# A change to a kernel

A Trainium2 kernel in Tile. Each change is traced through the code before it is run; then its result is given, and at the end why.

## The inputs

From the reference program:

~~~python
D_MODEL = 1024
BATCH = 1
SEQ = 256
DEPTH = 2
GRID_W = 64
CTX_LEN = 256
N_EVEN = (DEPTH + 1) // 2
N_ODD = DEPTH // 2
EPS = 1e-6
A_CH = D_MODEL // 2
CONV_K = 31
B_CH = D_MODEL // 2
B_HEADS = 8
B_HD = B_CH // B_HEADS
CHUNK = 128
IN_E = 2 * A_CH + 2 * B_CH
QK_NOPE = 128
QK_ROPE = 64
V_HD = 128
MLA_HEADS = D_MODEL // V_HD
Q_RANK = 384
KV_RANK = 256
IN_O = Q_RANK + KV_RANK + QK_ROPE
ROPE_AXIS = QK_ROPE // 2
ROPE_FREQS = ROPE_AXIS // 2
ROPE_BASE = 10000.0
Q_BLOCK = 128
ATTN_SCALE = (QK_NOPE + QK_ROPE) ** -0.5
D_FF = 2816
N_EXPERTS = 8
TOP_K = 2
D_EXPERT = 3584
kernel_name = 'hybrid_conv_gmlp_mla_moe_dit'
_drawn_inputs = setup_inputs
def setup_inputs(seed: int = 0) -> dict:
    key = jax.random.key(seed)
    ks = iter(jax.random.split(key, 64))
    def nrm(shape, s=1.0):
        return jax.random.normal(next(ks), shape, jnp.float32) * s
    def gain(shape):
        return 1.0 + nrm(shape, 0.02)
    D = D_MODEL
    return {
        'x': nrm((BATCH, SEQ, D)),
        'c': nrm((BATCH, D)),
        'ctx': nrm((BATCH, CTX_LEN, D)),
        'c_ctx': nrm((D,)),
        'w_ada': nrm((DEPTH, D, 6 * D), 0.5 * D ** -0.5),
        'b_ada': nrm((DEPTH, 6 * D), 0.02),
        'norm_g': gain((DEPTH, 2, D)),
        'e_w_in': nrm((N_EVEN, D, IN_E), D ** -0.5),
        'e_conv_w': nrm((N_EVEN, CONV_K, A_CH), CONV_K ** -0.5),
        'e_conv_b': nrm((N_EVEN, A_CH), 0.02),
        'e_ln_a_g': gain((N_EVEN, A_CH)),
        'e_ln_a_b': nrm((N_EVEN, A_CH), 0.02),
        'e_ln_v_g': gain((N_EVEN, B_CH)),
        'e_ln_v_b': nrm((N_EVEN, B_CH), 0.02),
        'e_w_s': nrm((N_EVEN, B_HEADS, CHUNK, CHUNK), CHUNK ** -0.5),
        'e_b_s': gain((N_EVEN, B_HEADS, CHUNK)),
        'e_w_out': nrm((N_EVEN, A_CH + B_CH, D), (A_CH + B_CH) ** -0.5),
        'e_ffn_w1': nrm((N_EVEN, D, D_FF), D ** -0.5),
        'e_ffn_w3': nrm((N_EVEN, D, D_FF), D ** -0.5),
        'e_ffn_w2': nrm((N_EVEN, D_FF, D), D_FF ** -0.5),
        'o_w_in': nrm((N_ODD, D, IN_O), D ** -0.5),
        'o_g_q': gain((N_ODD, Q_RANK)),
        'o_g_kv': gain((N_ODD, KV_RANK)),
        'o_w_uq': nrm((N_ODD, Q_RANK, MLA_HEADS * (QK_NOPE + QK_ROPE)), Q_RANK ** -0.5),
        'o_w_ukv': nrm((N_ODD, KV_RANK, MLA_HEADS * (QK_NOPE + V_HD)), KV_RANK ** -0.5),
        'o_w_o': nrm((N_ODD, MLA_HEADS * V_HD, D), (MLA_HEADS * V_HD) ** -0.5),
        'o_router': nrm((N_ODD, D, N_EXPERTS), D ** -0.5),
        'o_exp_w1': nrm((N_ODD, N_EXPERTS, D, D_EXPERT), D ** -0.5),
        'o_exp_w3': nrm((N_ODD, N_EXPERTS, D, D_EXPERT), D ** -0.5),
        'o_exp_w2': nrm((N_ODD, N_EXPERTS, D_EXPERT, D), D_EXPERT ** -0.5),
        'final_g': gain((D,)),
    }
def setup_inputs(seed=0):
    import zlib
    import numpy as np
    out = dict(_drawn_inputs(seed))
    spreads = {}
    factors = {'ctx': 2.992,
     'norm_g': 3.029,
     'e_conv_b': 8.0,
     'e_ln_a_g': 22.596,
     'e_ln_a_b': 25.029,
     'e_ln_v_g': 8.0,
     'e_ln_v_b': 8.0,
     'e_b_s': 8.0,
     'o_g_q': 8.0,
     'o_g_kv': 8.0,
     'final_g': 19.71}
    for name, (base, spread) in spreads.items():
        noise = np.random.default_rng([zlib.crc32(name.encode()), seed]).standard_normal(out[name].shape)
        drawn = base * np.exp(spread * noise) if base else spread * noise
        out[name] = __import__('jax').numpy.asarray(drawn.astype(out[name].dtype))
    for name, factor in factors.items():
        out[name] = (out[name] * factor).astype(out[name].dtype)
    return out
~~~

## The kernel

This version passes the check below. Parts that the changes do not touch are left out, as marked.

~~~python
from contextlib import ExitStack
import numpy as np
import concourse.bacc as bacc
import concourse.bass as bass
import concourse.tile as tile
from concourse import mybir
from concourse.bass_utils import run_bass_kernel_spmd
from concourse._compat import with_exitstack
F32 = mybir.dt.float32
F32R = mybir.dt.float32r
I32 = mybir.dt.int32
AF = mybir.ActivationFunctionType
ALU = mybir.AluOpType
AX = mybir.AxisListType
PSUM = bass.MemoryType.PSUM
P = 128
D = 1024
KD = D // P
TX = 256
# ... lines 20 to 26 stand in the diff
FF_CUT = (0, 8, 15, 22)
HEADS = 8
ATTN_SCALE = 192 ** -0.5
N_EXP = 8
LATE = 8
ROOM = 2048
ROOMS = 8
MORE = 5
D_EXP = 3584
N_J = D_EXP // 512
# ... lines 37 to 39 left out
for _n, _w in (("cc", 16), ("ng", 64), ("bada", 192), ("cw", 4 * CONV_K), ("cb", 4), ("lag", 4), ("lab", 4),
# ... lines 41 to 46 left out
for _n, _w in (("ident", 128), ("tri", 128), ("iota", 128), ("lt", 64)):
# ... lines 48 to 52 left out
for _n, _w in (("cos", 256), ("sin", 256), ("both", 256), ("fold", 128), ("swap", 128), ("first", 1)):
# ... lines 54 to 56 left out
class Stream:
    def __init__(self, nc, pool, specs, loads_ahead, splits_ahead):
        self.nc, self.pool = nc, pool
        self.specs = specs
        self.loads_ahead, self.splits_ahead = loads_ahead, splits_ahead
        self.raws = {}
        self.order = []
        for s in specs:
            if s[1] not in self.order:
                self.order.append(s[1])
        self.pos = {k: i for i, k in enumerate(self.order)}
        self.last = {}
        for i, s in enumerate(specs):
            self.last[s[1]] = i
        self.src = {s[1]: s[2] for s in specs}
        self.at = {s[0]: i for i, s in enumerate(specs)}
        self.loaded = 0
        self.split = 0
        self.done = {}
        self.extra = None
        self.lent = {}
    def more_room(self, pool, n):
        self.extra, self.n_extra, self.since = pool, n, self.loaded
    def load_to(self, n):
        while self.loaded < min(n, len(self.order)):
            key = self.order[self.loaded]
            src = self.src[key]
            w = src.shape[1]
            pool, bufs = self.pool, ROOMS
            if self.extra and (self.loaded - self.since) % (ROOMS + self.n_extra) < self.n_extra:
                pool, bufs = self.extra, self.n_extra
            raw = pool.tile([P, ROOM], F32, tag="raw", name=f"raw{self.loaded}", bufs=bufs)
            n_dma = 2 if self.loaded in (2, 3) or len(self.order) - self.loaded <= LATE else 1
            for i in range(n_dma):
                c = slice(i * w // n_dma, (i + 1) * w // n_dma)
                self.nc.sync.dma_start(raw[:, c], src[:, c])
            self.raws[key] = raw
            self.loaded += 1
    def split_to(self, n):
        while self.split < min(n, len(self.specs)):
            name, key, _, off, size, exact = self.specs[self.split]
            self.load_to(self.pos[key] + 1)
            raw = self.raws[key][:, off : off + size]
            if exact:
                self.done[name] = raw
            else:
                if name in self.lent:
                    wh, wl = self.lent.pop(name)
                else:
                    wh = self.pool.tile([P, 1024], F32R, tag="wh", name=f"wh{self.split}")
                    wl = self.pool.tile([P, 1024], F32R, tag="wl", name=f"wl{self.split}")
                self.nc.scalar.copy(wh[:, :size], raw)
                self.nc.vector.tensor_sub(wl[:, :size], raw, wh[:, :size].bitcast(F32))
                self.done[name] = (wh, wl)
            if self.last[key] == self.split:
                del self.raws[key]
            self.split += 1
    def get(self, name):
        i = self.at[name]
        self.load_to(self.pos[self.specs[i][1]] + 1 + self.loads_ahead)
        self.split_to(i + 1 + self.splits_ahead)
        return self.done.pop(name)
def weight_order(w):
    specs = []
    def chunk(key, src, parts, exact=False):
        at, n = 0, 0
        while parts:
            piece, size = [], 0
            while parts and size + parts[0][1] <= ROOM:
                piece.append((parts[0][0], size, parts[0][1]))
                size += parts.pop(0)[1]
            for name, off, cols in piece:
                specs.append((name, (key, n), src[:, at : at + size], off, cols, exact))
            at, n = at + size, n + 1
    def ada(l, *cs):
        for c in cs:
            chunk(("ada", l, c), w["ada"][l, c], [(f"ada{l}_{c}_{h}", 2048) for h in range(2)], True)
    ada(0, 0)
    chunk(("win", 0), w["win"][0], [(f"win0{m}", 1024) for m in range(4)])
    ada(0, 1, 2, 3)
    chunk(("win", 1), w["win"][1], [(f"win1{m}", 1024) for m in range(4)])
    ada(0, 4, 5)
# ... lines 139 to 147 stand in the diff
        n = len(specs)
        chunk(("ffn", i), w["f13"][i], [(f"f{h}_{2 * i + f}", 1024) for f in range(2) for h in (1, 3)])
        ffn[2 * i], ffn[2 * i + 1] = specs[n : n + 2], specs[n + 2 : n + 4]
        del specs[n:]
    specs += ffn.pop(0) + ffn.pop(1)
    for t in range(3):
        for f in range(FF_CUT[t], FF_CUT[t + 1]):
            specs += ffn.pop(f, [])
        nk = FF_CUT[t + 1] - FF_CUT[t]
        for g in range(2):
            chunk(("f2", t, g), w[f"f2{t}"][g], [(f"f2_{t}_{4 * g + m}", nk * P) for m in range(4)])
    chunk("owin_kv", w["owkv"], [(f"owkv{m}", 1024) for m in range(3)])
    ada(1, 3, 4, 5)
    chunk("owin_q", w["owq"], [(f"owq{m}", 1024) for m in range(3)])
    ada(1, 6, 7)
    late = []
    for p in range(4):
        chunk(("pair", p), w["opair"][p], [(f"qr{p}", 384), (f"k{p}", 512), (f"qn{p}", 768), (f"v{p}", 512)])
        if p:
            late.append(specs.pop())
            specs += late[p - 2 : p - 1]
            ada(1, 7 + p)
    specs.append(late[2])
    for g in range(2):
        chunk(("wo", g), w["wo"][g], [(f"wo{4 * g + m}", 1024) for m in range(4)])
    ada(1, 11)
    steps = [(e, j) for e in range(N_EXP) for j in range(N_J)]
    def second(e, j):
        chunk(("e2", e, j), w["e2"][e, j], [(f"e2_{e}_{j}_{f}", 1024) for f in range(4)])
    for i, (e, j) in enumerate(steps):
# ... lines 178 to 182 left out
        for h in range(2):
            chunk(("e13", e, j, h), w["e13"][e, j, h], [(f"e13_{e}_{j}_{4 * h + k}", 1024) for k in range(4)])
# ... lines 185 to 187 left out
    second(*steps[-1])
    return specs
@with_exitstack
def trunk(ctx: ExitStack, tc, w, out, taps=None):
# ... lines 192 to 198 stand in the diff
    n_mm = [0]
    def bank(kind="mm"):
        if kind == "mm":
            i = n_mm[0] % 6
            n_mm[0] += 1
            kind = "A" if i < 4 else "B"
        bufs = {"A": 4, "B": 2, "C": 2}[kind]
        return ps.tile([P, 512], F32, tag=kind, bufs=bufs, name=f"bank{kind}")
    def scratch(dtype=F32):
        return tmp.tile([P, T], dtype, tag="tmp", name="scratch")
    def mm3(acc, wh, wl, ah, al, first, last):
        nc.tensor.matmul(acc, wh, ah, start=first, stop=False)
        nc.tensor.matmul(acc, wh, al, start=False, stop=False)
        nc.tensor.matmul(acc, wl, ah, start=False, stop=last)
    def hilo(hi, lo, src):
        nc.scalar.copy(hi, src)
        nc.vector.tensor_sub(lo, src, hi.bitcast(F32))
    def tap(name, ap):
        if name in taps:
            nc.sync.dma_start(taps[name], ap)
    prm = const.tile([P, N_PRM], F32, name="prm")
    nc.sync.dma_start(prm, w["prm"])
    right = ExitStack()
    xp = right.enter_context(tc.tile_pool(name="xp", bufs=1, side="right"))
# ... lines 223 to 229 stand in the diff
    def prm_(n):
        return prm[:, _PRM[n][0] : _PRM[n][0] + _PRM[n][1]]
    def cst_(n):
        return cst[:, _CST[n][0] : _CST[n][0] + _CST[n][1]]
    ident = cst_("ident")
    eps = const.tile([P, 1], F32, name="eps")
    nc.vector.memset(eps, EPS)
    ones = const.tile([P, P], F32, name="ones")
# ... lines 238 to 266 stand in the diff
        return l, c, acc, rows
    def ada_finish(l, c, acc, rows):
        for b in range(4):
            nc.tensor.transpose(acc[:, b * P : (b + 1) * P], rows[:, b * P : (b + 1) * P], ident)
        parts = acc.rearrange("p (b q r) -> p b r q", b=4, q=4)[:, :, :2, :]
        nc.vector.tensor_reduce(out=adaT[:, l, c], in_=parts, axis=AX.X, op=ALU.add)
        nc.vector.tensor_add(adaT[:, l, c], adaT[:, l, c], bada[:, l, c])
        s, c6 = c // 6, c % 6
        if c6 < 4:
            k = slice(2 * c6, 2 * c6 + 2)
            nc.vector.scalar_tensor_tensor(out=gsc[:, l, s, k, :], in0=adaT[:, l, c, 2:4, :], scalar=1.0,
                                           in1=ng[:, l, s, k, :], op0=ALU.add, op1=ALU.mult)
    def ada(l, *chunks):
        last = None
        for c in chunks:
            now = ada_sums(l, c)
            if last:
                ada_finish(*last)
            last = now
        ada_finish(*last)
# ... lines 287 to 289 left out
    class Sum:
        def __init__(self, n):
            self.n, self.acc, self.last = n, None, None
        def square(self, ap):
            if self.acc is None:
                self.acc = small.tile([P, T], F32, tag="sum", name="sum", bufs=2)[:, : self.n]
                nc.scalar.activation(self.acc, ap, AF.Square)
            else:
                if self.last is not None:
                    nc.vector.tensor_add(self.acc, self.acc, self.last)
                self.last = scratch()[:, : self.n]
                nc.scalar.activation(self.last, ap, AF.Square)
        def roots(self, count, then=None):
            nt = self.n // P
            t = bank("C")
            for j, part in enumerate((self.acc, self.last)):
                for i in range(nt):
                    nc.tensor.matmul(t[:, i : i + 1], part[:, i * P : (i + 1) * P], ones[:, 0:1],
                                     start=(i == 0 and j == 0), stop=(i == nt - 1 and j == 1))
            r = small.tile([P, 8], F32, tag="root", name="root")
            nc.scalar.activation(r[:, :nt], t[:, :nt], AF.Sqrt, bias=eps, scale=1.0 / count)
            if then:
                ready_for(then, r)
            nc.vector.reciprocal(r[:, 4 : 4 + nt], r[:, :nt])
            return r[:, 4 : 4 + nt]
        def rstd(self, count, then=None, between=None):
            r = self.roots(count, then)
            if between:
                between()
            out = bank()[:, : self.n]
            for i in range(self.n // P):
                nc.tensor.matmul(out[:, i * P : (i + 1) * P], r[:, i : i + 1].to_broadcast([P, P]), ident,
                                 start=True, stop=True)
            return out
    def outer(names, hi, lo, n_tok=T):
        accs = [bank() for _ in names]
        parts = [ws.get(nm) for nm in names]
        cut = KD - 3
        for k in range(cut):
            for acc, (wh, wl) in zip(accs, parts):
                mm3(acc[:, :n_tok], wh[:, k * P : (k + 1) * P], wl[:, k * P : (k + 1) * P], hi(k), lo(k), k == 0, False)
        for m, (acc, (wh, wl)) in enumerate(zip(accs, parts)):
            for k in range(cut, KD):
                mm3(acc[:, :n_tok], wh[:, k * P : (k + 1) * P], wl[:, k * P : (k + 1) * P], hi(k), lo(k), False, k == KD - 1)
            yield m, acc
    def one(name, hi, lo, n_tok, nk=KD):
        acc = bank()
        wh, wl = ws.get(name)
        for k in range(nk):
# ... lines 339 to 350 stand in the diff
            nc.vector.scalar_tensor_tensor(out=lo[:, c], in0=n[:, c], scalar=shift(l, s, k, r), in1=hi[:, c].bitcast(F32),
                                           op0=ALU.add, op1=ALU.subtract)
    def residual(k, acc, s):
        for r in range(2):
# ... lines 355 to 367 stand in the diff
        return [hq.tile([P, 4, T], F32R, tag="hq", name="hq") for _ in range(4)]
    def operand():
        h = quads()
        return (lambda k: h[k // 4][:, k % 4, :]), (lambda k: h[2 + k // 4][:, k % 4, :])
# ... lines 372 to 377 stand in the diff
        tap_l = mix.tile([P, CONV_K], F32R, name="tap_l")
        half = CONV_K // 2
        nc.gpsimd.memset(pad[:, :, :, :half], 0.0)
        nc.gpsimd.memset(pad[:, :, :, half + TX :], 0.0)
        cv = mix.tile([P, 4, T], F32, name="cv")
        u = mix.tile([P, 4, T], F32, name="u")
        cw = prm_("cw").rearrange("p (m j) -> p m j", m=4)
        hilo(tap_h, tap_l, cw[:, 3, :])
        mean_w = mix.tile([P, P], F32, name="mean_w")
        nc.gpsimd.memset(mean_w, 1.0 / 512)
        taps_left = []
        def pair(ap):
            return ap.rearrange("p (r t) -> p r t", r=2)
        def tap_step(m, j):
            o, i = pair(cv[:, m, :]), pad[:, m, :, j : j + TX]
            if j == (PE_TAPS if m == 3 else 0):
                nc.vector.tensor_scalar(out=o, in0=i, scalar1=cw[:, m, j : j + 1], scalar2=prm_("cb")[:, m : m + 1],
                                        op0=ALU.mult, op1=ALU.add)
            else:
                nc.vector.scalar_tensor_tensor(out=o, in0=i, scalar=cw[:, m, j : j + 1], in1=o,
                                               op0=ALU.mult, op1=ALU.add)
        def glu(m, val, gate):
            sg = scratch()
            nc.scalar.activation(sg, gate, AF.Sigmoid)
            nc.vector.tensor_mul(pad[:, m, :, half : half + TX], pair(val), pair(sg))
# ... lines 403 to 420 stand in the diff
        got = {}
        accs = [bank() for _ in range(4)]
        parts = []
# ... lines 424 to 443 stand in the diff
            got[m] = one(f"win1{m}", hi, lo, T)
            if m == 0:
                nc.sync.dma_start(ws_t, w["ws"])
                nc.sync.dma_start(bc, w["bc"])
                nc.sync.dma_start(cst[:, P:], w["cst"][:, P:])
            if m % 2:
                glu(2 + m // 2, got[m - 1], got[m])
            fill(6)
        ada(0, 4, 5)
        vacc = [bank() for _ in range(4)]
        for q in range(4):
            wh, wl = ws.get(f"winv{q}")
            for kk in range(2):
                k = 2 * q + kk
                c = slice(kk * 512, (kk + 1) * 512)
                for t in range(4):
                    tk = slice(t * P, (t + 1) * P)
                    nc.tensor.matmul(vacc[t], hi(k)[:, tk], wh[:, c], start=(k == 0), stop=False)
# ... lines 462 to 491 stand in the diff
            for t in range(4):
                for hd in (2 * m, 2 * m + 1):
                    o = 64 * (hd % 2)
                    nc.tensor.matmul(sacc[o : o + 64, t * P : (t + 1) * P], vs[t][:, hd * 64 : (hd + 1) * 64],
                                     ws_t[:, hd, :], start=True, stop=True, tile_position=(0, o))
            s = scratch()
            bb = bc[:, 2, m * P : (m + 1) * P].unsqueeze(1).to_broadcast([P, 4, P])
# ... lines 499 to 512 stand in the diff
                nc.vector.tensor_add(cv[:, 3, :], cv[:, 3, :], acc3)
            nc.tensor.matmul(mean, mean_w, cv[:, m, :], start=(m == 0), stop=(m == 3))
        var = Sum(T)
# ... lines 516 to 541 stand in the diff
    hi, lo = operand()
    modulated(0, rstd, 0, 1, hi(0), lo(0))
    ada_finish(*due[0])
    due.append(ada_sums(1, 2))
    modulated(1, rstd, 0, 1, hi(1), lo(1))
    ada_finish(*due[1])
    for k in range(2, KD):
        modulated(k, rstd, 0, 1, hi(k), lo(k))
    ada_finish(*due[2])
    with tc.tile_pool(name="ffn", bufs=1, side="right", reuse_waits="tile") as fp:
        gh = fp.tile([P, 8, T], F32R, name="gh")
        gl = fp.tile([P, 8, T], F32R, name="gl")
        def act(i, a1, a3):
            s = scratch()
            nc.scalar.activation(s, a1, AF.Silu)
            g = scratch()
            nc.vector.tensor_mul(g, s, a3)
            hilo(gh[:, i, :], gl[:, i, :], g)
            return s
        st = Sum(T)
        for t in range(3):
            f0, f1 = FF_CUT[t], FF_CUT[t + 1]
            f = f0
            if t == 0:
                got = []
                for m, acc in outer(["f1_0", "f3_0", "f1_1", "f3_1"], hi, lo):
                    got.append(acc)
# ... lines 569 to 583 left out
    due = [ada_sums(1, 3)]
    rstd = st.rstd(D, None, lambda: due.append(ada_sums(1, 4, "mm")))
    hi, lo = operand()
# ... lines 587 to 596 left out
    lp = right.enter_context(tc.tile_pool(name="lp", bufs=1, side="right", reuse_waits="tile"))
# ... lines 598 to 607 left out
    with tc.tile_pool(name="latent", bufs=1, side="left", reuse_waits="tile") as lt:
# ... lines 609 to 611 left out
        for m, acc in outer([f"owkv{m}" for m in range(3)], hi, lo):
# ... lines 613 to 634 left out
        due = [ada_sums(1, 6)]
# ... lines 636 to 644 left out
    op = left.enter_context(tc.tile_pool(name="heads", bufs=1, side="left", reuse_waits="tile"))
    att = ExitStack()
    late = att.enter_context(tc.tile_pool(name="late", bufs=2, side="left", reuse_waits="tile"))
    ap = att.enter_context(tc.tile_pool(name="att", bufs=2, side="left", reuse_waits="tile"))
    o_h = op.tile([P, HEADS, TX], F32R, name="o_h")
    o_l = op.tile([P, HEADS, TX], F32R, name="o_l")
    def project(p):
        wh, wl = ws.get(f"qr{p}")
        turn = bank()
# ... lines 654 to 658 left out
        wh, wl = ws.get(f"k{p}")
# ... lines 660 to 676 left out
        wh, wl = ws.get(f"qn{p}")
        acc = bank()
# ... lines 679 to 712 left out
    def values(p):
        wh, wl = ws.get(f"v{p}")
# ... lines 715 to 729 left out
    def attend(p, probs, v_h, v_l):
        for b in range(2):
            pt_h = late.tile([P, 4, TX], F32R, tag="pt_h", name="pt_h")
            pt_l = late.tile([P, 4, TX], F32R, tag="pt_l", name="pt_l")
            for qt in range(2):
                tp = bank("C")
                for t in range(4):
                    nc.tensor.transpose(tp[:, t * P : (t + 1) * P], probs[2 * b + qt][:, t * P : (t + 1) * P], ident)
                c = slice(qt * P, (qt + 1) * P)
                hilo(pt_h[:, :, c], pt_l[:, :, c], tp.rearrange("p (t q) -> p t q", t=4))
            if b == 0 and p < 3:
                extra = ada_sums(1, 8 + p, "mm")
            acc = bank()[:, :TX]
            hd = slice(b * P, (b + 1) * P)
            for t in range(4):
                mm3(acc, v_h[:, t, hd], v_l[:, t, hd], pt_h[:, t, :], pt_l[:, t, :], t == 0, t == 3)
            hilo(o_h[:, 2 * p + b, :], o_l[:, 2 * p + b, :], acc)
        if p < 3:
            ada_finish(*extra)
# ... lines 749 to 755 left out
        if p:
            v = values(p)
        o = attend(p, probs, *v)
    att.close()
    right.close()
    more = right.enter_context(tc.tile_pool(name="more", bufs=1, side="right", reuse_waits="tile"))
    ws.more_room(more, MORE)
    def third():
        return more.tile([P, 2, D], F32R, tag="xe", name="xe", bufs=1)
    early = third()
    ws.lent["e13_0_0_3"] = early[:, 0, :], early[:, 1, :]
    rt = prm_("rt").rearrange("p (k e) -> p k e", k=KD)
    route = ExitStack()
    rp = route.enter_context(tc.tile_pool(name="route", bufs=1, side="right", reuse_waits="tile"))
    acc = bank("C")
    for k in range(KD):
        nc.tensor.matmul(acc[:N_EXP, :1], rt[:, k, :], shift(1, 1, k, 0), start=(k == 0), stop=(k == KD - 1))
    col = rp.tile([N_EXP, 1], F32, name="col")
    nc.vector.tensor_copy(col, acc[:N_EXP, :1])
    nc.tensor.matmul(acc[:, :N_EXP], col.to_broadcast([N_EXP, P]), ident[:N_EXP, :N_EXP], start=True, stop=True)
# ... lines 776 to 780 left out
    raw_lg = bank("C")
    st = Sum(TX)
    ready_for(AF.Sqrt, o)
    def logits(k):
        for t in range(2):
            nc.tensor.matmul(raw_lg[:, t * 8 : t * 8 + 8], x1[:, k, t * P : (t + 1) * P], rtg[:, k, :],
                             start=(k == 0 and t == 0), stop=(k == KD - 1 and t == 1))
    for m in range(KD):
        acc = one(f"wo{m}", lambda k: o_h[:, k, :], lambda k: o_l[:, k, :], TX)
        if m == KD - 1:
            ws.split_to(ws.at["e13_0_0_3"] + 1)
        nc.vector.scalar_tensor_tensor(out=x1[:, m, :], in0=acc[:, :TX], scalar=gated(1, 0, m, 0),
                                       in1=x1[:, m, :], op0=ALU.mult, op1=ALU.add)
        st.square(x1[:, m, :])
        nc.scalar.activation(xg[:, m, :], x1[:, m, :], AF.Copy, scale=gain(1, 1, m, 0))
        if 0 < m <= 7:
            logits(m - 1)
    tap("att", x1)
    left.close()
    mo = left.enter_context(tc.tile_pool(name="moe", bufs=1, side="left", reuse_waits="tile"))
    tok_h = mo.tile([P, 2, D], F32R, name="tok_h")
    tok_l = mo.tile([P, 2, D], F32R, name="tok_l")
# ... lines 803 to 808 left out
    turned_x = [[bank() for _ in range(2)] for _ in range(2)]
    def turn_x(k):
        for t in range(2):
            nc.tensor.transpose(turned_x[t][k // 4][:, k % 4 * P : (k % 4 + 1) * P], xg[:, k, t * P : (t + 1) * P], ident)
    in_order = ExitStack()
    in_order.enter_context(tc.manual_schedule(engines={mybir.EngineType.PE, mybir.EngineType.Activation, mybir.EngineType.DVE}))
    for k in range(0, 4):
        turn_x(k)
    r = st.roots(D)
    for k in range(7, 8):
        logits(k)
    for t in range(2):
        nc.vector.scalar_tensor_tensor(out=lg[:, t, :], in0=raw_lg[:, t * 8 : t * 8 + 8], scalar=r[:, t : t + 1], in1=base,
                                       op0=ALU.mult, op1=ALU.add)
# ... lines 823 to 863 left out
            r = small.tile([P, 8], F32, tag="root", name="root")
# ... lines 865 to 883 left out
        acc = bank("C")
# ... lines 885 to 894 left out
    with tc.tile_pool(name="exp", bufs=2, side="right", reuse_waits="tile") as ep:
# ... lines 896 to 899 left out
            return ep.tile([P, 2, D], F32R, tag="xe", name="xe", bufs=2) if n_slots[0] % 3 else third()
        def hots(p):
            G = ep.tile([P, 2, 2, CAP], F32R, tag="G", name="G", bufs=1)
# ... lines 903 to 906 left out
        def gather(p):
            xe = [slots().rearrange("p h (k s) -> p h k s", k=KD) for _ in range(2)]
# ... lines 909 to 920 left out
        def spread(p):
            G, tp = Gs.pop(p), bank("C")
# ... lines 923 to 939 left out
        ws.splits_ahead = 3
# ... lines 941 to 960 left out
        def up(e, j):
            xe = xes[e]
            a1, a3 = ps.tile([P, 512], F32, tag="A", bufs=4, name="a1"), ps.tile([P, 512], F32, tag="A", bufs=4, name="a3")
            for k in range(KD):
                wh, wl = ws.get(f"e13_{e}_{j}_{k}")
# ... lines 966 to 978 left out
        def turn(g, last=False):
            tp = bank("C")
# ... lines 981 to 990 left out
        def down(e, j, t_h, t_l, fs=range(4)):
            if j == 0:
                ys[e] = [ps.tile([P, 512], F32, tag="B", bufs=2, name="yb") for _ in range(2)]
            yb = ys[e]
            for f in fs:
                wh, wl = ws.get(f"e2_{e}_{j}_{f}")
                first, last = j == 0 and f == 0, j == N_J - 1 and f == 3
# ... lines 998 to 1081 left out
        def overflow():
            G = ep.tile([P, 2, 2, CAP], F32R, tag="G", name="G", bufs=1)[:, 0].bitcast(F32)
# ... lines 1084 to 1086 left out
            xe, y = room[:, 0, :].rearrange("p (k s) -> p k s", k=KD), room[:, 1, :]
            def places(e, first):
                tp = bank("C")
# ... lines 1090 to 1098 left out
            for e in range(N_EXP):
# ... lines 1100 to 1112 left out
                for j in range(N_J):
                    a1, a3 = bank("A"), bank("A")
                    for k in range(KD):
                        if k % 2 == 0:
                            raw = wp.tile([P, ROOM], F32, tag="raw", name="raw", bufs=ROOMS)
# ... lines 1118 to 1125 left out
                    tp = bank("C")
# ... lines 1127 to 1129 left out
                    for f in range(4):
                        if f % 2 == 0:
                            raw = wp.tile([P, ROOM], F32, tag="raw", name="raw", bufs=ROOMS)
# ... lines 1133 to 1180 left out
def _tiles(wt, cols):
    wt = wt[:, cols] if cols is not None else wt
# ... lines 1183 to 1187 left out
def layouts(x, c, ctx, c_ctx, w_ada, b_ada, norm_g, e_w_in, e_conv_w, e_conv_b, e_ln_a_g, e_ln_a_b, e_ln_v_g, e_ln_v_b,
# ... lines 1189 to 1221 left out
    for t in range(3):
        wt = e_ffn_w2[0][FF_CUT[t] * P : FF_CUT[t + 1] * P]
# ... lines 1224 to 1257 left out
~~~

## The check

Each version is built for the chip and then run in the instruction-level simulator with its race detector on. The run must end, and the outputs must be finite and agree with the reference within bounds. A version can fail by a data race, a semaphore race, a deadlock, NaN or inf, wrong values, a read of memory that it has not written, or a refusal by the build. The simulator fills memory that was never written with NaN and refuses most reads of bytes that still belong to an earlier tile. Tile gives a tile its slot at its first write; tiles of one tag take their slots in the order in which the code first writes them, while other ready work may be reordered; a deadlock over slots is found when the kernel is built.

## Change 1, to the kernel above

~~~diff
--- before.py
+++ after.py
@@ -20,7 +20,7 @@
 T = 512
 EPS = 1e-6
 CONV_K = 31
-PE_TAPS = 16
+PE_TAPS = 14
 PADW = TX + CONV_K - 1
 GRID_W = 64
 N_FF = 22
@@ -139,9 +139,10 @@
     chunk("winv", w["win"][2], [(f"winv{q}", 1024) for q in range(4)])
     ada(0, 6, 7)
     chunk("winu", w["win"][3], [(f"winu{m}", 1024) for m in range(4)])
-    ada(0, 8, 9, 10, 11)
     for h in range(2):
         chunk(("wout", h), w["wout"][h], [(f"wout{h}{q}", 1024) for q in range(4)])
+        if h == 0:
+            ada(0, 8, 9, 10, 11)
     ada(1, 0, 1, 2)
     ffn = {}
     for i in range(N_FF // 2):
@@ -192,7 +193,7 @@
     nc = tc.nc
     taps = taps or {}
     const = ctx.enter_context(tc.tile_pool(name="const", bufs=1))
-    wp = ctx.enter_context(tc.tile_pool(name="wp", bufs=4))
+    wp = ctx.enter_context(tc.tile_pool(name="wp", bufs=3))
     ps = ctx.enter_context(tc.tile_pool(name="ps", bufs=1, space=PSUM))
     tmp = ctx.enter_context(tc.tile_pool(name="tmp", bufs=6))
     small = ctx.enter_context(tc.tile_pool(name="small", bufs=2))
@@ -223,7 +224,7 @@
     xT = xp.tile([P, KD, T], F32, name="xT")
     cst = const.tile([P, N_CST], F32, name="cst")
     nc.sync.dma_start(cst[:, :P], w["cst"][:, :P])
-    ws = Stream(nc, wp, weight_order(w), 7, 1)
+    ws = Stream(nc, wp, weight_order(w), 7, 0)
     for i in range(4):
         nc.sync.dma_start(xT[:, 2 * i : 2 * i + 2, :], w["x"][:, 2 * i : 2 * i + 2, :])
     ws.load_to(8)
@@ -238,29 +239,31 @@
     nc.vector.memset(ones, 1.0)
     cs = const.tile([P, KD, 32], F32, name="cs")
     nc.vector.memset(cs, 0.0)
+    idle = const.tile([P, 1], F32, name="idle")
+    def ready_for(func, after):
+        nc.scalar.activation(idle, after[:, 0:1], func, bias=eps, scale=0.0)
+    ready_for(AF.Silu, eps)
     nc.scalar.activation(cs[:, :, :2], prm_("cc").rearrange("p (k m) -> p k m", k=KD), AF.Silu)
     adaT = const.tile([P, 2, 12, 4, 2], F32, name="adaT")
     gsc = const.tile([P, 2, 2, KD, 2], F32, name="gsc")
     ng = prm_("ng").rearrange("p (l s k r) -> p l s k r", l=2, s=2, k=KD)
     bada = prm_("bada").rearrange("p (l c b r) -> p l c b r", l=2, c=12, b=4)
-    idle = const.tile([P, 1], F32, name="idle")
     def shift(l, s, k, r):
         return adaT[:, l, 6 * s + k // 2, k % 2, r : r + 1]
     def gain(l, s, k, r):
         return gsc[:, l, s, k, r : r + 1]
     def gated(l, s, k, r):
         return adaT[:, l, 6 * s + 4 + k // 4, k % 4, r : r + 1]
-    def ready_for(func, after):
-        nc.scalar.activation(idle, after[:, 0:1], func, bias=eps, scale=0.0)
     def ada_sums(l, c, kind="C", rows=True):
-        wt = [ws.get(f"ada{l}_{c}_{h}").rearrange("p (k n) -> p k n", k=4) for h in range(2)]
         acc = bank(kind)
-        for i in range(2):
-            for q in range(4):
-                k = 2 * q + i
-                nc.tensor.matmul(acc[32 * q : 32 * q + 32, :], cs[:, k, :], wt[k // 4][:, k % 4, :],
-                                 start=(i == 0), stop=(i == 1), tile_position=(0, 32 * q))
+        for h in range(2):
+            ada_half(l, c, h, acc)
         return ada_rows(l, c, acc) if rows else (l, c, acc)
+    def ada_half(l, c, h, acc):
+        wt = ws.get(f"ada{l}_{c}_{h}").rearrange("p (k n) -> p k n", k=4)
+        for q in range(4):
+            nc.tensor.matmul(acc[32 * q : 32 * q + 32, :], cs[:, 4 * h + q, :], wt[:, q, :],
+                             start=(h == 0), stop=(h == 1), tile_position=(0, 32 * q))
     def ada_rows(l, c, acc):
         rows = scratch()
         nc.scalar.copy(rows, acc)
@@ -339,12 +342,16 @@
             mm3(acc[:, :n_tok], wh[:, k * P : (k + 1) * P], wl[:, k * P : (k + 1) * P], hi(k), lo(k), k == 0, k == nk - 1)
         return acc
     x1 = const.tile([P, KD, TX], F32, name="x1")
-    def modulated(k, rstd, l, s, hi, lo):
+    def modulated(k, rstd, l, s, hi, lo, between=None):
         n = scratch()
         for r in range(2):
             c = slice(r * TX, (r + 1) * TX)
             nc.vector.scalar_tensor_tensor(out=n[:, c], in0=xT[:, k, c], scalar=gain(l, s, k, r), in1=rstd[:, c],
                                            op0=ALU.mult, op1=ALU.mult)
+        if between:
+            between()
+        for r in range(2):
+            c = slice(r * TX, (r + 1) * TX)
             nc.scalar.activation(hi[:, c], n[:, c], AF.Identity, bias=shift(l, s, k, r))
         for r in range(2):
             c = slice(r * TX, (r + 1) * TX)
@@ -355,13 +362,25 @@
             c = slice(r * TX, (r + 1) * TX)
             nc.vector.scalar_tensor_tensor(out=xT[:, k, c], in0=acc[:, c], scalar=gated(0, s, k, r),
                                            in1=xT[:, k, c], op0=ALU.mult, op1=ALU.add)
+    start = ExitStack()
+    start.enter_context(tc.manual_schedule(engines={mybir.EngineType.PE, mybir.EngineType.Activation, mybir.EngineType.DVE}))
+    ready_for(AF.Sqrt, cs[:, 0, :])
+    def warm(n, by=ones):
+        for _ in range(n):
+            nc.tensor.matmul(bank("B")[:, : by.shape[1]], ones, by, start=True, stop=True)
+    warm(13)
     st = Sum(T)
     for k in range(KD):
         st.square(xT[:, k, :])
-    for k in range(KD):
-        nc.tensor.matmul(bank("C"), ones, xT[:, k, :], start=True, stop=True)
-    rstd = st.rstd(D)
-    ada(0, 0)
+        if k in (0, 1, 4, 5, 6):
+            warm(1, xT[:, k, :])
+    acc = bank("C")
+    rstd = st.rstd(D, None, lambda: ada_half(0, 0, 0, acc))
+    warm(1, xT[:, 0, :])
+    ada_half(0, 0, 1, acc)
+    warm(2)
+    ada_finish(*ada_rows(0, 0, acc))
+    warm(1, xT[:, 0, :])
     left = ExitStack()
     hq = left.enter_context(tc.tile_pool(name="hq", bufs=4, side="left", reuse_waits="tile"))
     def quads():
@@ -372,6 +391,8 @@
     hi, lo = operand()
     with tc.tile_pool(name="mix", bufs=1, side="right", reuse_waits="tile") as mix:
         ws_t = mix.tile([P, 8, P], F32, name="ws_t")
+        pad_h = mix.tile([P, 2, PADW], F32R, name="pad_h")
+        pad_l = mix.tile([P, 2, PADW], F32R, name="pad_l")
         bc = mix.tile([P, 3, 512], F32, name="bc")
         pad = mix.tile([P, 4, 2, PADW], F32, name="pad")
         tap_h = mix.tile([P, CONV_K], F32R, name="tap_h")
@@ -403,18 +424,17 @@
             taps_left.extend([lambda j=j: tap_step(m, j) for j in range(PE_TAPS if m == 3 else 0, CONV_K)])
         def conv_products():
             acc = bank()
-            pad_h = mix.tile([P, 2, PADW], F32R, tag="v", name="pad_h", bufs=4)
-            pad_l = mix.tile([P, 2, PADW], F32R, tag="v", name="pad_l", bufs=4)
-            hilo(pad_h, pad_l, pad[:, 3])
             for j in range(PE_TAPS):
                 if j % 2 == 0:
-                    d = mix.tile([P, 2, 2, P], F32R, tag="v", name="d", bufs=4)
-                for i, tp in enumerate((tap_h, tap_l)):
-                    nc.scalar.activation(d[:, j % 2, i, :], ident, AF.Copy, scale=tp[:, j : j + 1].bitcast(F32))
-                mm3(pair(acc), d[:, j % 2, 0, :], d[:, j % 2, 1, :], pad_h[:, :, j : j + TX], pad_l[:, :, j : j + TX],
+                    d = scratch(F32R)
+                    for i in range(4):
+                        if j + i // 2 < PE_TAPS:
+                            tap = (tap_h, tap_l)[i % 2][:, j + i // 2 : j + i // 2 + 1]
+                            nc.scalar.activation(d[:, i * P : (i + 1) * P], ident, AF.Copy, scale=tap.bitcast(F32))
+                c = j % 2 * 2 * P
+                mm3(pair(acc), d[:, c : c + P], d[:, c + P : c + 2 * P], pad_h[:, :, j : j + TX], pad_l[:, :, j : j + TX],
                     j == 0, j == PE_TAPS - 1)
-                fill(1)
-            return acc
+                yield acc
         def fill(n):
             run(taps_left[:n])
             del taps_left[:n]
@@ -424,20 +444,50 @@
         def first(m, k):
             wh, wl = parts[m]
             mm3(accs[m], wh[:, k * P : (k + 1) * P], wl[:, k * P : (k + 1) * P], hi(k), lo(k), k == 0, k == KD - 1)
-        for k in range(KD):
-            if k % 2 == 0:
-                if k:
-                    ada(0, k // 2)
+        lend = u.rearrange("p m t -> p (m t)").bitcast(F32R)
+        ws.lent["win10"] = lend[:, :1024], lend[:, 1024:]
+        for k in range(2):
+            modulated(k, rstd, 0, 0, hi(k), lo(k), lambda: ws.split_to(ws.split + 1))
+            parts.append(ws.get(f"win0{k}"))
+        ws.split_to(ws.split + 2)
+        parts += [ws.get(f"win0{m}") for m in (2, 3)]
+        for m, k in ((0, 0), (1, 0), (0, 1), (1, 1)):
+            first(m, k)
+            warm(2)
+        acc = bank("C")
+        ada_half(0, 1, 0, acc)
+        ada_half(0, 1, 1, acc)
+        adas = ada_rows(0, 1, acc)
+        for k in range(2):
+            first(2, k)
+        ada_finish(*adas)
+        for k in range(2):
+            first(3, k)
+        warm(1, xT[:, 0, :])
+        order = (0, 2, 1, 3)
+        for c in range(1, 4):
+            for k in (2 * c, 2 * c + 1):
                 modulated(k, rstd, 0, 0, hi(k), lo(k))
-                if k == 0:
-                    parts += [ws.get(f"win0{m}") for m in range(4)]
-                modulated(k + 1, rstd, 0, 0, hi(k + 1), lo(k + 1))
-            if 0 < k < 6:
-                for m in range(4):
-                    first(m, k - 1)
-        for m in (0, 2, 1, 3):
-            for k in range(5, KD):
-                first(m, k)
+            if c < 3:
+                acc = bank("C")
+                ada_half(0, c + 1, 0, acc)
+                for m in order[:2]:
+                    first(m, 2 * c)
+                ada_half(0, c + 1, 1, acc)
+                adas = ada_rows(0, c + 1, acc)
+                for m in order[2:]:
+                    first(m, 2 * c)
+                ada_finish(*adas)
+                for m in order:
+                    first(m, 2 * c + 1)
+        ready_for(AF.Sigmoid, hi(KD - 1).bitcast(F32))
+        ws.split_to(ws.split + 1)
+        for pair_ in ((0, 2), (1, 3)):
+            for k in (KD - 2, KD - 1):
+                for m in pair_:
+                    first(m, k)
+        start.close()
+        ws.splits_ahead = 1
         for m in range(2):
             glu(m, accs[m], accs[2 + m])
         for m in range(4):
@@ -462,30 +512,34 @@
                     nc.tensor.matmul(vacc[t], hi(k)[:, tk], wl[:, c], start=False, stop=False)
                     nc.tensor.matmul(vacc[t], lo(k)[:, tk], wh[:, c], start=False, stop=(k == KD - 1))
             fill(6)
+        ws.splits_ahead = 2
         ada(0, 6, 7)
-        vs, stats = [], small.tile([P, 4, 2], F32, tag="vstat", name="vstat", bufs=1)
+        hilo(pad_h, pad_l, pad[:, 3])
+        vs, stats = [], small.tile([P, 4, 4], F32, tag="vstat", name="vstat", bufs=1)
+        total, off, dev, root = (stats[:, i, :] for i in range(4))
         for t in range(4):
             v = mix.tile([P, T], F32, tag="v", name="v", bufs=4)
-            nc.scalar.activation(v, vacc[t], AF.Gelu_apprx_tanh)
-            bn = small.tile([P, 6], F32, tag="bn", name="bn")
-            nc.vector.bn_stats(bn, v)
-            nc.vector.bn_aggr(stats[:, t, :], bn)
+            nc.scalar.activation(v, vacc[t], AF.Gelu_apprx_tanh, accum_out=total[:, t : t + 1])
             vs.append(v)
             fill(2)
-        vr = small.tile([P, 4], F32, tag="vr", name="vr", bufs=1)
-        nc.scalar.activation(vr, stats[:, :, 1], AF.Sqrt, bias=eps)
-        nc.vector.reciprocal(vr, vr)
+        nc.vector.tensor_scalar_mul(off, total, -1.0 / 512)
+        for t in range(4):
+            nc.scalar.activation(scratch(), vs[t], AF.Square, bias=off[:, t : t + 1], accum_out=dev[:, t : t + 1])
+        nc.scalar.activation(root, dev, AF.Sqrt, bias=eps, scale=1.0 / 512)
+        nc.vector.reciprocal(root, root)
+        nc.vector.tensor_mul(off, off, root)
         for t in range(4):
             v = vs[t]
-            nc.vector.tensor_scalar(out=v, in0=v, scalar1=stats[:, t, 0:1], scalar2=vr[:, t : t + 1],
-                                    op0=ALU.subtract, op1=ALU.mult)
+            nc.scalar.activation(v, v, AF.Identity, bias=off[:, t : t + 1], scale=root[:, t : t + 1])
             nc.gpsimd.tensor_mul(v, v, bc[:, 0, :])
             nc.gpsimd.tensor_add(v, v, bc[:, 1, :])
             fill(2)
+        late = ExitStack()
+        late.enter_context(tc.manual_schedule(engines={mybir.EngineType.PE, mybir.EngineType.Activation, mybir.EngineType.DVE}))
         for m in range(4):
             uacc = one(f"winu{m}", hi, lo, T)
+            fill((9, 5, 4, 0)[m])
             nc.scalar.activation(u[:, m, :], uacc, AF.Gelu_apprx_tanh)
-            fill(6)
         y = quads()
         for m in range(4):
             sacc = bank()
@@ -499,14 +553,31 @@
             nc.vector.tensor_add(s.rearrange("p (c i) -> p c i", c=4), sacc.rearrange("p (c i) -> p c i", c=4), bb)
             nc.gpsimd.tensor_mul(u[:, m, :], u[:, m, :], s)
             fill(2)
-        acc3 = conv_products()
-        for m in range(4):
-            hilo(y[0][:, m, :], y[2][:, m, :], u[:, m, :])
+        for j, acc3 in enumerate(conv_products()):
+            fill(1 if j < 6 else 0)
+            if j in (2, 5, 8, 11):
+                m = (2, 5, 8, 11).index(j)
+                hilo(y[0][:, m, :], y[2][:, m, :], u[:, m, :])
+        ready_for(AF.Sqrt, u[:, 3, :])
+        st = Sum(T)
+        def mix_out(h):
+            for q in range(4):
+                wh, wl = ws.get(f"wout{h}{q}")
+                for m in (2 * q, 2 * q + 1):
+                    acc = bank()
+                    for k in range(4):
+                        c = slice((m % 2 * 4 + k) * P, (m % 2 * 4 + k + 1) * P)
+                        mm3(acc, wh[:, c], wl[:, c], y[h][:, k, :], y[2 + h][:, k, :], k == 0, k == 3)
+                    yield m
+                    residual(m, acc, 0)
+                    if h:
+                        st.square(xT[:, m, :])
+        mean = bank("C")
+        first_half = mix_out(0)
+        for m in first_half:
             fill(2)
-        ada(0, 8, 9, 10, 11)
-        fill(8)
-        ready_for(AF.Sqrt, u[:, 3, :])
-        mean = bank("C")
+            if m == 5:
+                break
         for m in range(4):
             if m == 3:
                 fill(len(taps_left))
@@ -516,26 +587,32 @@
         for m in range(4):
             nc.vector.tensor_sub(cv[:, m, :], cv[:, m, :], mean)
             var.square(cv[:, m, :])
-        ra = var.rstd(512, AF.Silu)
-        for m in range(4):
-            n = scratch()
+        for m in first_half:
+            pass
+        due = []
+        ra = var.rstd(512, AF.Silu, lambda: due.append(ada_sums(0, 8)))
+        due.append(ada_sums(0, 9, "mm", False))
+        ns = [scratch() for _ in range(4)]
+        for m, n in enumerate(ns):
             nc.vector.tensor_mul(n, cv[:, m, :], ra)
-            a = scratch()
-            nc.scalar.activation(a, n, AF.Silu, bias=prm_("lab")[:, m : m + 1], scale=prm_("lag")[:, m : m + 1])
+        for m, a in enumerate(ns):
+            nc.scalar.activation(a, a, AF.Silu, bias=prm_("lab")[:, m : m + 1], scale=prm_("lag")[:, m : m + 1])
             hilo(y[1][:, m, :], y[3][:, m, :], a)
-        st = Sum(T)
+            if m == 0:
+                ada_finish(*due[0])
+            elif m == 1:
+                due[1] = ada_rows(*due[1])
+                due.append(ada_sums(0, 10))
+                ada_finish(*due[1])
+            elif m == 2:
+                due.append(ada_sums(0, 11, "mm"))
         ready_for(AF.Sqrt, a)
-        for h in range(2):
-            for q in range(4):
-                wh, wl = ws.get(f"wout{h}{q}")
-                for m in (2 * q, 2 * q + 1):
-                    acc = bank()
-                    for k in range(4):
-                        c = slice((m % 2 * 4 + k) * P, (m % 2 * 4 + k + 1) * P)
-                        mm3(acc, wh[:, c], wl[:, c], y[h][:, k, :], y[2 + h][:, k, :], k == 0, k == 3)
-                    residual(m, acc, 0)
-                    if h:
-                        st.square(xT[:, m, :])
+        for d in due[2:]:
+            ada_finish(*d)
+        ws.splits_ahead = 1
+        late.close()
+        for m in mix_out(1):
+            pass
     tap("mix", xT)
     due = [ada_sums(1, 0)]
     rstd = st.rstd(D, AF.Silu, lambda: due.append(ada_sums(1, 1, "mm")))
~~~

### Trace

Step 1. The hunks in order.
- `PE_TAPS` goes 16 to 14. This is a loop count.
- `weight_order`: chunks `ada(0, 8..11)` move between the two `wout` chunks.
- Pool `wp`: default `bufs` goes 4 to 3. This covers tags `wh` and `wl`; `raw` keeps `bufs=ROOMS`, 8.
- `Stream(..., 7, 0)`: `splits_ahead` is 0 at first.
- `idle` and `ready_for` move up; `ada_sums` is split into `ada_half` (PSUM bank kind C or mm).
- `modulated` gains `between`.
- Startup: `manual_schedule` on PE, Activation and DVE; `warm` writes tag B banks; the first half of ada 0 is issued inside `rstd`.
- `mix`: `pad_h` and `pad_l` become tiles of their own; `d` comes from `scratch`.
- First projection: `u` is lent to `win10`; the loop over chunks is rewritten.
- Value statistics use `accum_out`; a second `manual_schedule` begins; `conv_products` is now a generator.
- `mix_out` is a generator, stopped at m = 5 and resumed; the tail issues ada 8 to 11.

Step 2. `PE_TAPS = 14`. With `j` from 0 to 13 in pairs, `d` is made at j = 0, 2, ..., 12. The test `j + i // 2 < PE_TAPS` is at most 12 + 1 = 13, so all four columns are written. The DVE taps for m = 3 begin at 14, and the `tap_step` initial case uses `j == PE_TAPS`. The counts agree. `tap` inside `conv_products` is a local name, so `tap("mix", xT)` still calls the function.

Step 3. `ada_half`. The old code multiplied `cs[:, k, :]` with `wt[k // 4][:, k % 4, :]`. The new code uses `cs[:, 4 * h + q, :]` with `wt[:, q, :]` of half h, which gives the same k set. Each quadrant 32q gets `start` at h = 0 and `stop` at h = 1. The Trainium skill's PSUM page states that `first_mm` clears the bank within the quadrants written, so four quadrant groups in one bank stay independent. The sum is unchanged.

Step 4. Moved names. `ready_for(AF.Silu, eps)` reads `eps`, written by `nc.vector.memset(eps, EPS)` earlier, and writes `idle`, now made above it. `ready_for(AF.Sqrt, cs[:, 0, :])` reads `cs` after its memset. `warm` reads `ones` and writes a bank that nobody reads. No unwritten read here.

Step 5. PSUM at the start. `n_mm` is 0 when `rstd` takes `out = bank()`, so it is A. The four `accs` are then n = 1, 2, 3 (A) and 4 (B). A holds 4 and B holds 1 of 2. Each `warm(2)` before `first(3, 0)` uses B tiles with no reader, which are released at completion. After `first(3, 0)` one B bank is still free for `warm(1, xT[:, 0, :])`. C has two banks: the `roots` tile `t` and `acc` for ada 0, later one ada accumulator per chunk. Tag counts suffice.

Step 6. Raw slots. Names `ada0_0_0` and `ada0_0_1` are specs 0 and 1. `get` at key position p loads to p + 8, so raw p + 7 needs a slot freed by an earlier raw, that of p - 1 if they are freed in order. For ada halves the readers of p - 1 are already issued. No circular wait appears there.

Step 7. Split slots in the first projection. Specs 2 to 5 are `win00` to `win03`, 1024 columns each and not exact. Each takes one `wh` and one `wl` from the pool, unless the name is in `ws.lent`. Printed entries in `lent` are `"win10"` and, much later, `"e13_0_0_3"`. Run by hand:
- After ada 0, `split` is 2.
- k = 0: `between` is `ws.split_to(ws.split + 1)`, splitting `win00`: `wh` slot 1 of 3. `get("win00")` has `i + 1 + 0` = 3, nothing more.
- k = 1: `win01` takes slot 2.
- `ws.split_to(ws.split + 2)`: `win02` takes slot 3, and `win03` asks for a fourth.
The question is whether a slot can be released before `win03` is written.

Step 8. Who holds `win00`. `first(m, k)` reads `parts[m]`, and `parts[0]` is `win00`. Its uses run from `first(0, 0)` to `first(0, KD - 1)`, the last in the loop `for pair_ in ((0, 2), (1, 3))`. The same holds for `win01` and `win02` as `parts[1]` and `parts[2]`. So none of the three `wh` slots is free until k = 7 has been multiplied.

Step 9. Whether PE can reach those last uses without `win03`. `first(3, 0)` and `first(3, 1)` stand in `for k in range(2): first(3, k)`, before any `first(m, 2)`. Under `manual_schedule` for PE the code order holds, and `start.close()` comes only after the last `first`. PE therefore cannot pass `first(3, 0)` without `win03`; `win03` waits for the release of `win00`, `win01` or `win02`; each of these waits for later PE matmuls.
On Activation the blockage is earlier still: `nc.scalar.copy(wh[:, :size], raw)` for `win03` precedes the Identity activations for k = 2, whose `hi(2)` the later `first(0, 2)` needs. That is a second closed cycle, and it does not depend on PE order.

Step 10. Test of escapes. `lend` covers one pair, 1024 + 1024 columns of `u`, and is keyed `win10`, spec index after ada 1 to 3; `lent.pop(name)` is not met for `win03`. The tile calls for `wh` and `wl` give no `bufs`, so the pool's 3 applies. The old code had 4, exactly the four parts held. Nothing printed adds a slot. `more_room` affects only `raw`, and much later. The cycle stands on every schedule.

Step 11. Remaining places. With `splits_ahead = 2` and 3 slots, splitting X + 2 needs the slot of X - 1, whose matmuls are issued already. `mix_out(0)` stops at its yield for m = 5 and resumes at `residual(5, ...)`, so no residual is lost. Its order of gets, `wout0*`, ada 8 to 11, `wout1*`, matches the moved chunks. `off` is -total/512, and `v * root + off * root` is the normalised value. `pad_h` and `pad_l` add 2 × 2 × 286 × 4 = 4576 bytes, while the `wp` cut frees 8192, so space does not grow from these two.

Step 12. Weighing. The only fault found is the fourth `wh`/`wl` tile against three slots, certain by count and met while slots are assigned, before anything runs. The forecast is a deadlock over slots found at build, at the split of `win03`.

Verdict before the run: it deadlocks (chance of passing: 4 in 100).

### Result

The version deadlocked.

~~~text
DeadlockException: Deadlock detected!
Tile wh5_275 (needed by I-277, InstTensorCopy from kernel.py::108) is waiting for a slot of tag 'wh' of pool 'wp' (bufs=3); all of that tag's slots are held by wh2_250, wh3_263, wh4_271.
Tile raw13_360 (needed by I-361, InstDMACopy from kernel.py::92) is waiting for a slot of tag 'raw' of pool 'wp' (bufs=8); all of that tag's slots are held by raw10_279, raw11_310, raw12_316, raw3_89, raw6_96, raw7_98, raw8_197, raw9_258.
If the tiles on a line above must be live at the same time, raise bufs= for their tag or give some of them another tag.
  line 1330, in kernel: with tile.TileContext(nc, schedule_with_timeline_sim=False) as tc:
~~~

## Trying a fix

Steps 7 to 9 found this fault. `wh5_275` is `win03`; `wh2_250`, `wh3_263` and `wh4_271` are `win00` to `win02`, filling `bufs=3`. The second line follows: `raw3_89` awaits that split, blocking `raw13_360`. Four pairs must live; `win10` already borrows `u` as fifth.

~~~diff
--- before.py
+++ after.py
@@ -194,5 +194,5 @@
     taps = taps or {}
     const = ctx.enter_context(tc.tile_pool(name="const", bufs=1))
-    wp = ctx.enter_context(tc.tile_pool(name="wp", bufs=3))
+    wp = ctx.enter_context(tc.tile_pool(name="wp", bufs=4))
     ps = ctx.enter_context(tc.tile_pool(name="ps", bufs=1, space=PSUM))
     tmp = ctx.enter_context(tc.tile_pool(name="tmp", bufs=6))
~~~

Four slots hold `win00` to `win03`, and `win10` takes the lent `u`, so none of these splits waits for a later matmul; `raw3` is released and `raw13` follows. The main risk is space: 8192 bytes return to `wp`, while `pad_h` and `pad_l` add 4576 and the `v` slots shrink by 960, about 3616 over the old kernel. A second fault in the new tail may also have been hidden. Both seem less likely than a pass. Chance of passing: 87 in 100.

The patched version was refused by the build.

~~~text
DOES NOT COMPILE: [INTERNAL_ERROR] [NCC_INLA001] Unhandled exception with message: === BIR verification failed ===
Reason: Instruction output is consumed by FP32r matmult I-520 but is not rounded to FP32r
Instruction: I-993
Opcode: Activation
Instruction Source: (Activation: I-993)Source Kernel "kernel:"File "kernel.py",line 542
Output index: 0
Argument AP:
Access Pattern: [[2048,128],[1,512]]
Offset: 0
Memory Location: {u_238}@SB<0,196064>(128x8192)#Internal DebugInfo: <u_238||[128, 4, 512]>
[cut]
~~~

### A second try, on top of the first

The first fault is gone: no slot deadlock remains, and a fault that it hid now shows. `u_238` is the float32 tile `u`. The change lends it, through `.bitcast(F32R)`, to `win10`, so FP32r matmults such as I-520 read that memory location. I-993 at line 542, an Activation with 512 output columns at offset 0, is likely the Gelu into `u[:, 0, :]`, which writes unrounded float32. It comes after the `win10` products, yet the build judges the location, not the order. The lent pair needs a float32r tile of its own. Declaring `u` itself as float32r would round the Gelu. Two tiles of one tag with `bufs=1` keep the borrowed space, as tag `v` once held `pad_h` and `v`. The dump is cut.

~~~diff
--- before.py
+++ after.py
@@ -402,5 +402,4 @@
         nc.gpsimd.memset(pad[:, :, :, half + TX :], 0.0)
         cv = mix.tile([P, 4, T], F32, name="cv")
-        u = mix.tile([P, 4, T], F32, name="u")
         cw = prm_("cw").rearrange("p (m j) -> p m j", m=4)
         hilo(tap_h, tap_l, cw[:, 3, :])
@@ -445,5 +444,6 @@
             wh, wl = parts[m]
             mm3(accs[m], wh[:, k * P : (k + 1) * P], wl[:, k * P : (k + 1) * P], hi(k), lo(k), k == 0, k == KD - 1)
-        lend = u.rearrange("p m t -> p (m t)").bitcast(F32R)
+        lend = mix.tile([P, 4, T], F32R, tag="u", name="lend", bufs=1).rearrange("p m t -> p (m t)")
+        u = mix.tile([P, 4, T], F32, tag="u", name="u", bufs=1)
         ws.lent["win10"] = lend[:, :1024], lend[:, 1024:]
         for k in range(2):
~~~

`lend` now receives only the rounded `win10` pair, and `u` only float32 data that no FP32r matmult reads. Both need 8192 bytes per partition in one slot, so space stays equal. `lend` is written first; the first write of `u` is the `winu0` Gelu, long after the last `win10` product, so no cycle forms. The risk is another refusal behind this one, or a fault in the new tail that the simulator has not yet reached. Chance of passing: 85 in 100.

The patched version passed the check.

The run confirms that both refusals are gone and that the build, the values and the space hold; the patched version was not run on a chip. The patch cures the slot cycle. It gives up the change's cut of `wp` to three slots, and so the 8192 bytes that this freed. The loan to `win10` stays, now through `lend`, with `u` waiting for its last use. This second edit only meets the build's rule: the rounded pair was already read before the Gelu wrote `u`, so the printed code shows no wrong value that the edit removes. The new `lend` tile was tested only together with `bufs=4`.

## Why change 1 failed

The rule that decides the deadlock: a tile needs a free slot of its tag at its first write, a slot is freed only by its tile's last use, and under `manual_schedule` an engine cannot pass an instruction that waits for a slot to reach the work that would free one. Before the change the pool's default of 4 gave each of the four parts held in `parts` a slot, so the splits of `win00` to `win03` did not wait for `first`.

The second fault has a rule of its own, which the refusal states: an output that an FP32r matmult consumes must be rounded to FP32r. As the two builds show, the bitcast loan of `u` broke it although the borrowed pair itself was written rounded, because `u` also takes a float32 output. With two tiles in one slot each keeps one dtype, and that build passed. Before the change `u` was never lent, and `wh` and `wl` for `win10` were float32r tiles from `wp`.

On a chip. The build stops while the instructions are being ordered, so no program exists and nothing reaches a chip.

The trace in hindsight. Steps 7 to 9 decided it, and they hold. The result bears out step 10 on escapes: nothing supplied a fourth slot. Step 10 read the loan of `u` for its size and key, but did not ask what dtype its other writers give it; the second refusal lay there, and step 12 named only the slots. The trace did not foresee the raw line of the message, since step 6 spoke only of ada halves. The space count in step 11 rested on the `wp` cut; the patched version returns those 8192 bytes and still fits. Its later places were not reached by the first build, and the patched version passed them with four slots, so its claim for `splits_ahead = 2` and three slots was not tested. Step 11 also left out `outer`, which takes the four pairs `f1_0`, `f3_0`, `f1_1` and `f3_1` before its first product.

To carry over. When a change lowers a pool's `bufs` or moves splits under `manual_schedule`, count the tiles of each tag whose last reader comes after the next tile's first write, and compare that count with the slots. When it lends a tile to FP32r matmults through a bitcast, check that every other write to that tile is rounded to FP32r too.
